# A change to a kernel

A Trainium2 kernel in Tile. Each change is traced through the code before it is run; then its result is given, and at the end why.

## The inputs

From the reference program:

~~~python
D_MODEL = 1024
BATCH = 1
SEQ = 512
DEPTH = 1
HEAD_DIM = 64
HEADS_PER_GROUP = 4
ATTN_PAIRS = ((128, 1), (512, 4), (2048, 16))
N_GROUPS = 3
N_ATTN_HEADS = N_GROUPS * HEADS_PER_GROUP
ATTN_WIDTH = N_ATTN_HEADS * HEAD_DIM
ATTN_OUT_WIDTH = HEADS_PER_GROUP * HEAD_DIM
ATTN_BLOCK = 128
ALIBI_MAX_EXP = 8.0
CONF_WIDTH = 768
CONF_KERNEL = 31
SC_WIDTH = 768
SC_KERNEL = 3
N_BRANCHES = 3
D_FF = 2816
FFN_KERNEL = 3
NORM_EPS = 1e-6
IN_WIDTHS = (ATTN_WIDTH, ATTN_WIDTH, ATTN_WIDTH, CONF_WIDTH, CONF_WIDTH, SC_WIDTH, SC_WIDTH, SC_WIDTH, N_BRANCHES * D_MODEL)
IN_WIDTH = 3 * ATTN_WIDTH + 2 * CONF_WIDTH + 3 * SC_WIDTH + N_BRANCHES * D_MODEL
kernel_name = 'hybrid_dilated_attn_conformer_shortconv_block'
_first_inputs = setup_inputs
_narrow_inputs = setup_inputs
~~~

The reference program's inputs, by name, type and shape:

~~~text
x: float32 [1, 512, 1024]
norm1_g: float32 [1, 1024]
w_in: float32 [1, 1024, 9216]
conf_dw_w: float32 [1, 31, 768]
conf_dw_b: float32 [1, 768]
conf_ln_g: float32 [1, 768]
conf_ln_b: float32 [1, 768]
w_conf_out: float32 [1, 768, 1024]
sc_dw_w: float32 [1, 3, 768]
w_sc_out: float32 [1, 768, 1024]
w_attn_out: float32 [1, 256, 1024]
w_o: float32 [1, 1024, 1024]
norm2_g: float32 [1, 1024]
w_up: float32 [1, 1024, 5632]
ffn_dw_w: float32 [1, 3, 5632]
w_down: float32 [1, 2816, 1024]
final_g: float32 [1024]
~~~

## The kernel

This version passes the check below.

~~~python
from collections import deque
from contextlib import ExitStack
import numpy as np
import concourse.bass as bass
import concourse.tile as tile
from concourse import mybir
from concourse._compat import with_exitstack
F32 = mybir.dt.float32
F32R = mybir.dt.float32r
AF = mybir.ActivationFunctionType
ALU = mybir.AluOpType
AX = mybir.AxisListType
P = 128
D = 1024
S = 512
KD = D // P
HEADS = 4
HD = 64
CONF = 768
KC = CONF // P
CONF_K = 31
DFF = 2816
KF = DFF // P
EPS = 1e-6
NEG = -1e30
N_HEADS_ALL = 12
UNIT = 8
N_UNITS = 1280
MID = 1
WARM, WIDE = 16, 256
EVERY = 1
RAW = 3
KEEP = 3
CONV = 1.4
GAP = 2
BUSY, FREE = 2.4, 2.7
G1, G2 = 0, 8
CW = 16
CB = CW + KC * CONF_K
LG = CB + KC
LB = LG + KC
SW = LB + KC
FW = SW + KC * 3
NPAR = FW + 2 * KF * 3
BRANCHES = (("w_sc_out", 2, KC), ("w_attn_out", 0, 2), ("w_conf_out", 1, KC))
def weight_units():
    aw = CONF // P
    a0, g0 = 18, 18 + aw
    b0, c0, x0 = 30, 36, 42
    gate0 = 48
    u = []
    for j in range(KC):
        for k in range(KD):
            u += [("w_in", k, a0 + j), ("w_in", k, g0 + j)]
    for g in range(3):
        for m in (0, 6):
            for p in range(2):
                u += [("w_in", k, m + 2 * g + p) for k in range(KD)]
        if g == 0:
            for k in range(KD):
                u += [("w_in", k, 12 + p) for p in range(2)]
    for k in range(KD):
        u += [("w_in", k, 14 + p) for p in range(4)]
    for j in range(KC):
        for m in (c0, x0, b0):
            u += [("w_in", k, m + j) for k in range(KD)]
    for name, br, n in BRANCHES:
        for s in range(KD + 1):
            if s < KD:
                u += [("w_in", k, gate0 + br * KD + s) for k in range(KD)]
            if s >= 1:
                u += [(name, k, s - 1) for k in range(n)]
    for j in range(KD):
        u += [("w_o", k, j) for k in range(KD)]
    for j in range(KF):
        for m in (j, KF + j):
            u += [("w_up", k, m) for k in range(KD)]
    for k in range(KF):
        u += [("w_down", k, c) for c in range(KD)]
    assert len(u) == N_UNITS
    return u
def score_bias():
    slopes = np.exp2(-8.0 * np.arange(1, N_HEADS_ALL + 1, dtype=np.float32) / np.float32(N_HEADS_ALL)).astype(np.float32)
    i = np.arange(P)
    out = np.zeros((4, P, 512), np.float32)
    q, k = i[:, None], np.arange(256)[None, :]
    steps = q + P - k
    ok = (steps >= 0) & (steps <= 128)
    for p in range(2):
        for h in range(2):
            b = np.where(ok, -(slopes[2 * p + h] * steps.astype(np.float32)), np.float32(NEG))
            out[p, :, h * 256 : (h + 1) * 256] = b
    s1 = i[:, None] - i[None, :]
    s2 = s1 // 4
    ok1 = (s1 >= 0) & (s1 <= 128)
    ok2 = (s1 >= 0) & (s2 <= 128) & (s1 % 4 == 0)
    for p in range(2):
        for h in range(2):
            b1 = np.where(ok1, -(slopes[4 + 2 * p + h] * (s1 * 4).astype(np.float32)), np.float32(NEG))
            b2 = np.where(ok2, -(slopes[8 + 2 * p + h] * (s2 * 16).astype(np.float32)), np.float32(NEG))
            out[2 + p, :, h * 256 : h * 256 + 128] = b1
            out[2 + p, :, h * 256 + 128 : (h + 1) * 256] = b2
    return out
def selector():
    s = np.zeros((4, 256), np.float32)
    for h in range(4):
        s[h, (h // 2) * 128 + (h % 2) * 64 : (h // 2) * 128 + (h % 2) * 64 + 64] = 1.0
    return s
@with_exitstack
def trunk(ctx: ExitStack, tc: tile.TileContext, xT, wts, par, bias, sel, ident, fg, out):
    nc = tc.nc
    cp = ctx.enter_context(tc.tile_pool(name="cp", bufs=1))
    wp = ctx.enter_context(tc.tile_pool(name="wp", bufs=3))
    tp = ctx.enter_context(tc.tile_pool(name="tp", bufs=56))
    sp = ctx.enter_context(tc.tile_pool(name="sp", bufs=2))
    kp = ctx.enter_context(tc.tile_pool(name="kp", bufs=8))
    pp = ctx.enter_context(tc.tile_pool(name="pp", bufs=8, space=bass.MemoryType.PSUM))
    V, A, T = nc.vector, nc.scalar, nc.tensor
    def t512(dt=F32, name="t", w=512):
        return tp.tile([P, w], dt, tag="t", name=name)
    def ps512(name="ps"):
        return pp.tile([P, 512], F32, tag="ps", name=name)
    chunks = {}
    def prep(c, load=((0, UNIT * P),), work=True):
        if c not in chunks:
            w32s[c] = wp.tile([P, UNIT * P], F32, tag="w32", name=f"w32_{c}", bufs=4)
            hi = wp.tile([P, UNIT * P], F32R, tag="whi", name=f"whi_{c}", bufs=WB)
            lo = wp.tile([P, UNIT * P], F32R, tag="wlo", name=f"wlo_{c}", bufs=WB)
            chunks[c] = (hi, lo)
        for a, b in load:
            nc.sync.dma_start(w32s[c][:, a:b], wts[c][:, a:b])
        if work:
            with ExitStack() as order:
                if c == 2:
                    for q in last:
                        order.enter_context(tc.issue_after(q))
                w_split(c, slice(0, UNIT * P))
    w32s = {}
    anchor = [None]
    def w_split(c, s):
        hi, lo = (q[:, s] for q in chunks[c])
        A.copy(hi, w32s[c][:, s])
        anchor[0] = V.tensor_tensor(out=lo, in0=w32s[c][:, s], in1=hi.bitcast(F32), op=ALU.subtract).ins
    WB = 4
    AHEAD = 2
    state = {"unit": 0, "prepped": 0}
    def take(n=1):
        u = state["unit"]
        c, o = divmod(u, UNIT)
        assert o + n <= UNIT
        while state["prepped"] <= min(c + AHEAD, N_UNITS // UNIT - 1):
            prep(state["prepped"])
            state["prepped"] += 1
        state["unit"] += n
        hi, lo = chunks[c]
        return hi[:, o * P : (o + n) * P], lo[:, o * P : (o + n) * P]
    def mm3(ps, w, x, first, last):
        T.matmul(ps, w[0], x[0], start=first, stop=False)
        T.matmul(ps, w[0], x[1], start=False, stop=False)
        T.matmul(ps, w[1], x[0], start=False, stop=last)
    zero = cp.tile([P, WIDE], F32R, name="zero")
    V.memset(zero.bitcast(F32), 0.0)
    warm = ps512("warm")
    for _ in range(WARM):
        T.matmul(warm[:, :WIDE], zero[:, :P], zero, start=True, stop=True)
    ones32 = cp.tile([P, P], F32, name="ones32")
    V.memset(ones32, 1.0)
    ones = cp.tile([P, P], F32R, name="ones")
    A.copy(ones, ones32)
    par_sb = cp.tile([P, NPAR], F32, name="par_sb")
    def pc(i):
        return par_sb[:, i : i + 1]
    xts = [t512(name=f"xT{k}") for k in range(KD)]
    prep(0, work=False, load=((0, 256),))
    nc.sync.dma_start(xts[0], xT[0])
    nc.sync.dma_start(par_sb[:, :CW], par[:, :CW])
    prep(0, work=False, load=((256, 1024),))
    for k in range(1, 4):
        nc.sync.dma_start(xts[k], xT[k])
    for h in range(2):
        prep(1, work=False, load=((h * 512, h * 512 + 512),))
        for k in range(4 + 2 * h, 6 + 2 * h):
            nc.sync.dma_start(xts[k], xT[k])
    nc.sync.dma_start(par_sb[:, CW:], par[:, CW:])
    state["prepped"] = 2
    ident_sb = cp.tile([P, P], F32, name="ident_sb")
    sel32 = cp.tile([4, 256], F32, name="sel32")
    sel_sb = cp.tile([4, 256], F32R, name="sel_sb")
    last = []
    def split(src, name, hi_scale=None, into=None):
        hi, lo = into or (t512(F32R, name + "h"), t512(F32R, name + "l"))
        if hi_scale is None:
            A.copy(hi, src)
            V.tensor_tensor(out=lo, in0=src, in1=hi.bitcast(F32), op=ALU.subtract)
        else:
            a = A.activation(hi, src, AF.Copy, scale=hi_scale)
            b = V.scalar_tensor_tensor(out=lo, in0=src, scalar=hi_scale, in1=hi.bitcast(F32), op0=ALU.mult, op1=ALU.subtract)
            last[:] = [a.ins, b.ins]
        return hi, lo
    def tt(out, a, b, op):
        V.tensor_tensor(out=out, in0=a, in1=b, op=op)
    def sumup(parts, name):
        acc = t512(name=name + "acc")
        tt(acc, parts[0], parts[1], ALU.add)
        for q in parts[2:]:
            tt(acc, acc, q, ALU.add)
        return split(acc, name + "s")
    def colsum(hi, lo, name):
        ps = ps512(name + "ps")
        T.matmul(ps, ones, hi, start=True, stop=False)
        T.matmul(ps, ones, lo, start=False, stop=True)
        return ps
    def rsqrt_of(ps, n, name):
        a = t512(name=name + "a")
        V.tensor_scalar(out=a, in0=ps, scalar1=1.0 / n, scalar2=EPS, op0=ALU.mult, op1=ALU.add)
        y = t512(name=name + "y")
        A.activation(y, a, AF.Sqrt)
        r = t512(name=name + "r")
        V.reciprocal(out=r, in_=y)
        A.activation(y, r, AF.Square)
        V.scalar_tensor_tensor(out=y, in0=y, scalar=-0.5, in1=a, op0=ALU.mult, op1=ALU.mult)
        V.scalar_tensor_tensor(out=r, in0=y, scalar=1.5, in1=r, op0=ALU.add, op1=ALU.mult)
        return r
    class Queue:
        def __init__(self):
            self.q = deque()
        def add(self, fn, cost=0.7):
            self.q.append((cost, fn))
        credit = 0.0
        def run(self, budget):
            self.credit += budget
            while self.q and self.credit > 0:
                cost, fn = self.q.popleft()
                with tc.issue_after(anchor[0]):
                    fn()
                self.credit -= cost
        def drain(self):
            self.run(1e9)
    due = {}
    now = [0]
    starts = deque()
    def later(n, fn):
        due.setdefault(now[0] + n, []).append(fn)
    def slot():
        now[0] += 1
        for fn in due.pop(now[0], ()):
            fn()
        if starts and now[0] % EVERY == 0:
            starts.popleft()()
        conv.run(BUSY if due else FREE)
    xg = []
    for k in range(KD):
        with ExitStack() as order:
            for q in last:
                order.enter_context(tc.issue_after(q))
            w_split(k // 4, slice(k % 4 * 256, (k % 4 + 1) * 256))
            xg.append(split(xts[k], f"xg{k}", pc(G1 + k)))
    box = {}
    def squares():
        sq = []
        for k in range(KD):
            q = t512(name=f"sq{k}")
            A.activation(q, xts[k], AF.Square)
            sq.append(q)
        return sumup(sq, "n1")
    def hn_of(k):
        def fn():
            y = t512(name=f"hy{k}")
            V.scalar_tensor_tensor(out=y, in0=xts[k], scalar=pc(G1 + k), in1=box["r1"], op0=ALU.mult, op1=ALU.mult)
            hn[k] = split(y, f"hn{k}")
        return fn
    hn = [None] * KD
    conv = Queue()
    apad = []
    cacc = [None] * KC
    def conf_in(j, between=None):
        pa, pg = ps512(f"pa{j}"), ps512(f"pg{j}")
        for k in range(KD):
            if between and k == MID:
                between()
            wa, wg = take(), take()
            mm3(pa, wa, xg[k], k == 0, k == KD - 1)
            mm3(pg, wg, xg[k], k == 0, k == KD - 1)
        return pa, pg
    def conf_gate(j, pa, pg):
        r1 = box["r1"]
        g = t512(name=f"cg{j}")
        tt(g, pg, r1, ALU.mult)
        A.activation(g, g, AF.Sigmoid)
        a = t512(name=f"ca{j}", w=512 + CONF_K - 1)
        V.memset(a[:, : CONF_K - 1], 0.0)
        av = a[:, CONF_K - 1 :]
        tt(av, pa, r1, ALU.mult)
        tt(av, av, g, ALU.mult)
        apad.append(a)
    def conv_tasks(j):
        def first():
            cacc[j] = t512(name=f"cc{j}")
            V.tensor_scalar(out=cacc[j], in0=apad[j][:, 0:512], scalar1=pc(CW + j * CONF_K), scalar2=pc(CB + j), op0=ALU.mult, op1=ALU.add)
        def tap(t):
            return lambda: V.scalar_tensor_tensor(
                out=cacc[j], in0=apad[j][:, t : t + 512], scalar=pc(CW + j * CONF_K + t), in1=cacc[j], op0=ALU.mult, op1=ALU.add
            )
        return [first] + [tap(t) for t in range(1, CONF_K)]
    conf = [None] * KC
    def ln_tasks():
        def mean_sum():
            parts = sumup(cacc, "lm")
            later(2, lambda: mean(parts))
        def mean(parts):
            ps = colsum(*parts, "lm")
            box["mu"] = t512(name="mu")
            A.activation(box["mu"], ps, AF.Copy, scale=1.0 / CONF)
            for i in range(2):
                later(1 + i, lambda i=i: centre(i))
        def centre(i):
            for j in range(3 * i, 3 * i + 3):
                tt(cacc[j], cacc[j], box["mu"], ALU.subtract)
                q = t512(name=f"lq{j}")
                A.activation(q, cacc[j], AF.Square)
                box[f"lq{j}"] = q
            if i == 1:
                later(1, var_sum)
        def var_sum():
            parts = sumup([box[f"lq{j}"] for j in range(KC)], "lv")
            later(2, lambda: var(parts))
        def var(parts):
            box["lr"] = rsqrt_of(colsum(*parts, "lv"), CONF, "lv")
            for i in range(2):
                later(1 + i, lambda i=i: done(i))
        def done(i):
            for j in range(3 * i, 3 * i + 3):
                tt(cacc[j], cacc[j], box["lr"], ALU.mult)
                y = t512(name=f"cy{j}")
                A.activation(y, cacc[j], AF.Silu, scale=pc(LG + j), bias=pc(LB + j))
                conf[j] = split(y, f"cf{j}")
        conv.add(mean_sum, 5)
    def perm(ap):
        return ap.rearrange("p (i c) -> p c i", c=4)
    def qk_tile(name, permuted):
        ps = ps512(name)
        for k in range(KD):
            mm3(ps, take(), hn[k], k == 0, k == KD - 1)
        hi, lo = t512(F32R, name + "h"), t512(F32R, name + "l")
        if permuted:
            v4 = lambda t: t.rearrange("p (c i) -> p c i", c=4)
            A.copy(v4(hi), perm(ps))
            tt(v4(lo), perm(ps), v4(hi.bitcast(F32)), ALU.subtract)
        else:
            A.copy(hi, ps)
            tt(lo, ps, hi.bitcast(F32), ALU.subtract)
        return hi, lo
    def k_blocks(name):
        hi, lo = (kp.tile([P, 1024], F32R, tag="kb", name=name + n) for n in "hl")
        v = lambda q, h: q[h * HD : (h + 1) * HD].rearrange("p (t h i) -> p t h i", t=4, h=2)
        for q in (hi, lo):
            for h in range(2):
                nc.gpsimd.memset(v(q.bitcast(F32), h)[:, :, 1 - h], 0.0)
        ps = ps512(name)
        for k in range(KD):
            mm3(ps, take(), hn[k], k == 0, k == KD - 1)
        for h in range(2):
            src = perm(ps[h * HD : (h + 1) * HD])
            A.copy(v(hi, h)[:, :, h], src)
            tt(v(lo, h)[:, :, h], src, v(hi.bitcast(F32), h)[:, :, h], ALU.subtract)
        return hi, lo
    vt = {}
    U = {}
    stats = {}
    def v_tiles(s, n):
        pss = [ps512(f"pv{s}{t}") for t in range(4)]
        for k in range(KD):
            wh, wl = take(n // P)
            for t in range(4):
                if s == 0:
                    xh, xl = (q[:, t * P : (t + 1) * P] for q in hn[k])
                else:
                    xh, xl = (perm(q)[:, t] for q in hn[k])
                o = pss[t][:, :n]
                T.matmul(o, xh, wh, start=k == 0, stop=False)
                T.matmul(o, xl, wh, start=False, stop=False)
                T.matmul(o, xh, wl, start=False, stop=k == KD - 1)
            if k % (2 if s else 4) == 1 and k < KD - 1:
                slot()
        for t in range(4):
            ps = pss[t]
            hi, lo = t512(F32R, f"v{s}{t}h"), t512(F32R, f"v{s}{t}l")
            A.copy(hi[:, :n], ps[:, :n])
            tt(lo[:, :n], ps[:, :n], hi[:, :n].bitcast(F32), ALU.subtract)
            vt[s, t] = (hi, lo)
        slot()
    def block(s, t, p, qk, nm, l):
        n = 128 if (s == 0 and t == 0) else 256
        sc = t512(name=f"sc{s}{t}{p}")
        scv = sc[:, : 2 * n].rearrange("p (h k) -> p h k", h=2)
        bv = bias_sb[2 * s + p].rearrange("p (h k) -> p h k", h=2)[:, :, 256 - n :]
        qs = slice(t * P, (t + 1) * P)
        def scores(o, x, y):
            T.matmul(o, x[0], y[0], start=True, stop=False)
            T.matmul(o, x[0], y[1], start=False, stop=False)
            T.matmul(o, x[1], y[0], start=False, stop=True)
        if s == 0:
            q, k = qk[0]
            ks = slice(max(t - 1, 0) * P, (t + 1) * P)
            for h in range(2):
                ps = ps512(f"psc{s}{t}{p}{h}")
                rows = slice(h * HD, (h + 1) * HD)
                scores(ps[:, :n], [x[rows, qs] for x in q[p]], [x[rows, ks] for x in k[p]])
                V.scalar_tensor_tensor(out=scv[:, h], in0=ps[:, :n], scalar=HD**-0.5, in1=bv[:, h], op0=ALU.mult, op1=ALU.add)
        else:
            ps = ps512(f"psc{s}{t}{p}")
            for g, (q, k) in enumerate(qk):
                o = ps.rearrange("p (h g i) -> p g h i", h=2, g=2)[:, g]
                scores(o, [x[:, qs] for x in q[p]], [x[:, t * 256 : (t + 1) * 256] for x in k[p]])
            V.scalar_tensor_tensor(out=sc, in0=ps, scalar=HD**-0.5, in1=bias_sb[2 * s + p], op0=ALU.mult, op1=ALU.add)
        c0 = t * 4 + p * 2
        V.tensor_reduce(out=nm[:, c0 : c0 + 2], in_=scv, op=ALU.max, axis=AX.X, negate=True)
        for h in range(2):
            A.activation(scv[:, h], scv[:, h], AF.Exp, bias=nm[:, c0 + h : c0 + h + 1], accum_out=l[:, c0 + h : c0 + h + 1])
        later(GAP, lambda: block_t(s, t, p, n, sc, scv))
    def block_t(s, t, p, n, sc, scv):
        pt = ps512(f"pt{s}{t}{p}")
        nb = n // P
        for h in range(2):
            for b in range(nb):
                T.transpose(pt[:, (b * 2 + h) * P : (b * 2 + h + 1) * P], scv[:, h, b * P : (b + 1) * P], ident_sb)
        w = nb * 256
        hi, lo = t512(F32R, f"pth{s}{t}{p}"), t512(F32R, f"ptl{s}{t}{p}")
        A.copy(hi[:, :w], pt[:, :w])
        tt(lo[:, :w], pt[:, :w], hi[:, :w].bitcast(F32), ALU.subtract)
        later(1, lambda: block_v(s, t, p, nb, hi, lo))
    def block_v(s, t, p, nb, hi, lo):
        po = ps512(f"po{s}{t}{p}")
        for b in range(nb):
            if s == 0:
                vv, co = vt[0, max(t - 1, 0) + b], p * P
            else:
                vv, co = vt[1, t], b * 256 + p * P
            vh, vl = (q[:, co : co + P] for q in vv)
            bs = slice(b * 256, (b + 1) * 256)
            T.matmul(po[:, :256], vh, hi[:, bs], start=b == 0, stop=False)
            T.matmul(po[:, :256], vh, lo[:, bs], start=False, stop=False)
            T.matmul(po[:, :256], vl, hi[:, bs], start=False, stop=b == nb - 1)
        for h in range(2):
            rows = slice(h * HD, (h + 1) * HD)
            if s == 0:
                A.copy(U[s, p][rows, t * P : (t + 1) * P], po[rows, h * P : (h + 1) * P])
            else:
                A.copy(perm(U[s, p][rows])[:, t], po[rows, h * P : (h + 1) * P])
        if (s, t, p) == (1, 3, 1):
            later(1, combine_rows)
    def attn_tasks(s, qk):
        nm = sp.tile([P, 16], F32, tag=f"nm{s}", name=f"nm{s}")
        l = sp.tile([P, 16], F32, tag=f"l{s}", name=f"l{s}")
        stats[s] = (nm, l)
        for p in range(2):
            U[s, p] = t512(name=f"U{s}{p}")
        for t in range(4):
            for p in range(2):
                starts.append(lambda t=t, p=p: block(s, t, p, qk, nm, l))
    oT = [None, None]
    def combine_rows():
        rows = {}
        for i, nm in enumerate(("m", "l")):
            for s in range(2):
                ps = ps512(f"st{nm}{s}")
                for t in range(4):
                    T.transpose(ps[0:4, t * P : (t + 1) * P], stats[s][i][:, t * 4 : (t + 1) * 4], ident_sb)
                r = t512(name=f"row{nm}{s}")[0:4]
                if s == 0:
                    A.copy(r, ps[0:4])
                else:
                    A.copy(perm(r), ps[0:4].rearrange("p (c i) -> p c i", c=4))
                rows[nm, s] = r
        mn = t512(name="mn")[0:4]
        tt(mn, rows["m", 0], rows["m", 1], ALU.min)
        e = {}
        den = t512(name="den")[0:4]
        for s in range(2):
            d = rows["m", s]
            tt(d, mn, d, ALU.subtract)
            A.activation(d, d, AF.Exp)
            e[s] = d
            tt(rows["l", s], rows["l", s], d, ALU.mult)
        tt(den, rows["l", 0], rows["l", 1], ALU.add)
        V.reciprocal(out=den, in_=den)
        f = {}
        for s in range(2):
            tt(e[s], e[s], den, ALU.mult)
            hi, lo = t512(F32R, f"fh{s}")[0:4], t512(F32R, f"fl{s}")[0:4]
            A.copy(hi, e[s])
            tt(lo, e[s], hi.bitcast(F32), ALU.subtract)
            f[s] = (hi, lo)
        for p in range(2):
            later(3 + p, lambda p=p: combine_out(f, p))
    def combine_out(f, p):
        if True:
            for s in range(2):
                ps = ps512(f"F{s}{p}")
                T.matmul(ps, sel_sb[:, p * P : (p + 1) * P], f[s][0], start=True, stop=False)
                T.matmul(ps, sel_sb[:, p * P : (p + 1) * P], f[s][1], start=False, stop=True)
                tt(U[s, p], ps, U[s, p], ALU.mult)
            tt(U[0, p], U[0, p], U[1, p], ALU.add)
            oT[p] = split(U[0, p], f"oT{p}")
    short = [None] * KC
    def sc_in(j):
        pt = []
        for n in "cxb":
            ps = ps512(f"p{n}{j}")
            for k in range(KD):
                mm3(ps, take(), hn[k], k == 0, k == KD - 1)
            slot()
            pt.append(ps)
            if n == "c":
                c = t512(name=f"sc_c{j}")
                A.copy(c, ps)
            elif n == "x":
                tt(c, ps, c, ALU.mult)
                y = t512(name=f"sc_y{j}")
                A.activation(y, c, AF.Copy, scale=pc(SW + 3 * j + 2))
                for t in (1, 0):
                    d = 2 - t
                    V.scalar_tensor_tensor(
                        out=y[:, d:], in0=c[:, : 512 - d], scalar=pc(SW + 3 * j + t), in1=y[:, d:], op0=ALU.mult, op1=ALU.add
                    )
            else:
                tt(y, ps, y, ALU.mult)
                short[j] = split(y, f"sh{j}")
    got = {}
    def factors():
        box["r1"] = rsqrt_of(colsum(*parts, "n1"), D, "n1")
        for i in range(2):
            conf_gate(i, *got[i])
    for j in range(KC):
        got[j] = conf_in(j, factors if j == 2 else None)
        if j == 0:
            parts = squares()
        if j < 2:
            continue
        conf_gate(j, *got[j])
        for k in {2: (0, 1), 3: (2, 3, 4), 4: (5, 6, 7), 5: ()}[j]:
            hn_of(k)()
        if j % 2 == 1:
            for i in (0, 2) if j == 3 else (4,):
                for a, b in zip(conv_tasks(i), conv_tasks(i + 1)):
                    conv.add(a)
                    conv.add(b)
        conv.run(CONV)
    ln_tasks()
    nc.sync.dma_start(ident_sb, ident)
    nc.sync.dma_start(sel32, sel)
    A.copy(sel_sb, sel32)
    bias_sb = []
    for i in range(4):
        t = t512(name=f"bias{i}")
        nc.sync.dma_start(t, bias[i])
        bias_sb.append(t)
    def qk_pair(g):
        out = []
        for m in "qk":
            o = []
            for p in range(2):
                o.append(k_blocks(f"kb{g}{p}") if m == "k" and g else qk_tile(f"{m}{g}{p}", g > 0))
                slot()
            out.append(o)
        return out
    qk0 = qk_pair(0)
    v_tiles(0, 256)
    attn_tasks(0, [qk0])
    qk12 = [qk_pair(1), qk_pair(2)]
    v_tiles(1, 512)
    attn_tasks(1, qk12)
    for j in range(KC):
        sc_in(j)
    mixed = [None] * KD
    def gate(j, br):
        ps = ps512(f"gt{j}{br}")
        for k in range(KD):
            mm3(ps, take(), hn[k], k == 0, k == KD - 1)
        g = t512(name=f"sg{j}{br}")
        A.activation(g, ps, AF.Sigmoid)
        return g
    def merge(j, br, g):
        ps = ps512(f"mo{j}{br}")
        x = {0: oT, 1: conf, 2: short}[br]
        assert None not in x
        for k in range(len(x)):
            mm3(ps, take(), x[k], k == 0, k == len(x) - 1)
        tt(g, ps, g, ALU.mult)
        if mixed[j] is None:
            mixed[j] = g
        else:
            tt(mixed[j], mixed[j], g, ALU.add)
        if br == BRANCHES[-1][1]:
            mixed[j] = split(mixed[j], f"mx{j}")
    for _, br, n in BRANCHES:
        for s in range(KD + 1):
            if s < KD:
                g = gate(s, br)
                slot()
            if s >= 1:
                merge(s - 1, br, before)
                if n > 2:
                    slot()
            before = g
    assert not due
    xr = []
    for k in range(KD):
        t = t512(name=f"xr{k}")
        nc.sync.dma_start(t, xT[k])
        xr.append(t)
    xg2 = []
    sq2 = []
    x1 = []
    for j in range(KD):
        ps = ps512(f"wo{j}")
        for k in range(KD):
            mm3(ps, take(), mixed[k], k == 0, k == KD - 1)
        tt(xr[j], ps, xr[j], ALU.add)
        x1.append(xr[j])
        xg2.append(split(xr[j], f"xh{j}", pc(G2 + j)))
        q = t512(name=f"s2{j}")
        A.activation(q, xr[j], AF.Square)
        sq2.append(q)
        if j == 1:
            acc2 = t512(name="acc2")
            tt(acc2, sq2[0], sq2[1], ALU.add)
        elif j > 1:
            tt(acc2, acc2, q, ALU.add)
    h2 = [None] * KD
    x1t = [[None, None] for _ in range(4)]
    n2s = split(acc2, "n2s")
    def norm2():
        hi, lo = n2s
        ps = ps512("n2ps")
        T.matmul(ps, ones, hi, start=True, stop=False)
        T.matmul(ps, ones, lo, start=False, stop=True)
        box["r2"] = rsqrt_of(ps, D, "n2")
    def h2_of(k):
        y = t512(name=f"h2y{k}")
        V.scalar_tensor_tensor(out=y, in0=x1[k], scalar=pc(G2 + k), in1=box["r2"], op0=ALU.mult, op1=ALU.mult)
        h2[k] = split(y, f"h2{k}")
    def x1_rows(t, hf):
        ps = ps512(f"xt{t}{hf}")
        for i in range(4):
            T.transpose(ps[:, i * P : (i + 1) * P], x1[hf * 4 + i][:, t * P : (t + 1) * P], ident_sb)
        o = t512(name=f"x1t{t}{hf}")
        A.copy(o, ps)
        x1t[t][hf] = o
    ff = [None] * KF
    def up_mm(j, m, x):
        ps = ps512(f"up{m}{j}")
        for k in range(KD):
            mm3(ps, take(), x[k], k == 0, k == KD - 1)
        return ps
    def up_conv(j, m, ps, raw):
        w = FW + 3 * (m * KF + j)
        c = t512(name=f"uc{m}{j}")
        if raw:
            u = t512(name=f"uu{m}{j}")
            tt(u, ps, box["r2"], ALU.mult)
            ps = u
        A.activation(c, ps, AF.Copy, scale=pc(w + 2))
        for t in (1, 0):
            d = 2 - t
            V.scalar_tensor_tensor(out=c[:, d:], in0=ps[:, : 512 - d], scalar=pc(w + t), in1=c[:, d:], op0=ALU.mult, op1=ALU.add)
        return c
    def f_split(k):
        if k < 8:
            both = kp.tile([P, 1024], F32R, tag="kb", name=f"fb{k}")
            parts[k] = split(ff[k], None, into=(both[:, :512], both[:, 512:]))
        else:
            parts[k] = split(ff[k], f"fh{k}")
    parts = {}
    for j in range(KF):
        raw = j < RAW
        pss = []
        for m in range(2):
            pss.append(up_mm(j, m, xg2 if raw else h2))
            if j == m == 0:
                norm2()
                for k in range(KD):
                    h2_of(k)
        cs = [up_conv(j, m, pss[m], raw) for m in range(2)]
        A.activation(cs[0], cs[0], AF.Silu)
        f = t512(name=f"ff{j}")
        tt(f, cs[0], cs[1], ALU.mult)
        ff[j] = f
        if j == KF - 2:
            for k in range(3):
                f_split(k)
        if RAW <= j < RAW + 8:
            x1_rows((j - RAW) // 2, (j - RAW) % 2)
    fg_sb = [t512(name=f"fg{h}") for h in range(2)]
    for h in range(2):
        nc.sync.dma_start(fg_sb[h], fg[:, h * 512 : (h + 1) * 512].broadcast_to([P, 512]))
    base = state["unit"] // UNIT
    def wd(k):
        c = base + k
        while state["prepped"] <= min(c + AHEAD, N_UNITS // UNIT - 1):
            prep(state["prepped"])
            state["prepped"] += 1
        return chunks[c]
    acc = {}
    def down(k, t, halves=(0, 1)):
        fh, fl = (q[:, t * P : (t + 1) * P] for q in parts[k])
        for h in halves:
            if k == 0:
                acc[t, h] = ps512(f"dn{t}{h}")
            o = acc[t, h]
            wh, wl = (q[:, h * 512 : (h + 1) * 512] for q in wd(k))
            T.matmul(o, fh, wh, start=k == 0, stop=False)
            T.matmul(o, fl, wh, start=False, stop=False)
            T.matmul(o, fh, wl, start=False, stop=k == KF - 1)
    def rows_of(t, sums):
        a = sp.tile([P, 1], F32, tag="fa", name=f"fa{t}")
        r = sp.tile([P, 1], F32, tag="fr", name=f"fr{t}")
        z = sp.tile([P, 1], F32, tag="fz", name=f"fz{t}")
        tt(a, sums[0], sums[1], ALU.add)
        V.tensor_scalar(out=a, in0=a, scalar1=1.0 / D, scalar2=EPS, op0=ALU.mult, op1=ALU.add)
        A.activation(z, a, AF.Sqrt)
        V.reciprocal(out=r, in_=z)
        tt(z, r, r, ALU.mult)
        V.scalar_tensor_tensor(out=z, in0=z, scalar=-0.5, in1=a, op0=ALU.mult, op1=ALU.mult)
        V.scalar_tensor_tensor(out=r, in0=z, scalar=1.5, in1=r, op0=ALU.add, op1=ALU.mult)
        return r
    def residual(t, h):
        q = x1t[t][h]
        tt(q, acc[t, h], q, ALU.add)
        ss = sp.tile([P, 1], F32, tag=f"ss{h}", name=f"ss{t}{h}")
        junk = t512(name=f"jk{t}{h}")
        A.activation(junk, q, AF.Square, accum_out=ss)
        return ss
    def finish(t, sums):
        y = x1t[t]
        nc.gpsimd.tensor_tensor(out=y[0], in0=y[0], in1=fg_sb[0], op=ALU.mult)
        r = rows_of(t, sums)
        V.scalar_tensor_tensor(out=y[1], in0=y[1], scalar=r, in1=fg_sb[1], op0=ALU.mult, op1=ALU.mult)
        A.activation(y[0], y[0], AF.Copy, scale=r)
        for h in range(2):
            nc.sync.dma_start(out[t * P : (t + 1) * P, h * 512 : (h + 1) * 512], y[h])
    for k in range(3, KF):
        f_split(k)
    for t in ((0, 1), (2, 3)):
        for k in range(2):
            for i in t:
                down(k, i)
    for k in range(2, KF - KEEP):
        for t in range(4):
            down(k, t)
    for t in range(4):
        sums = []
        for h in range(2):
            for k in range(KF - KEEP, KF):
                down(k, t, (h,))
            sums.append(residual(t, h))
        finish(t, sums)
def pack_weights(a):
    mats = {n: a[n][0] for n in ("w_in", "w_conf_out", "w_sc_out", "w_attn_out", "w_o", "w_up", "w_down")}
    units = weight_units()
    out = np.empty((N_UNITS // UNIT, P, UNIT, P), np.float32)
    for i, (m, k, c) in enumerate(units):
        out[i // UNIT, :, i % UNIT, :] = mats[m][k * P : (k + 1) * P, c * P : (c + 1) * P]
    return out.reshape(N_UNITS // UNIT, P, UNIT * P)
def pack_params(a):
    def rows(v):
        return np.asarray(v).reshape(-1, P).T
    def taps(w):
        k, c = w.shape
        return np.transpose(w.reshape(k, c // P, P), (2, 1, 0)).reshape(P, -1)
    cols = [
        rows(a["norm1_g"][0]),
        rows(a["norm2_g"][0]),
        taps(a["conf_dw_w"][0]),
        rows(a["conf_dw_b"][0]),
        rows(a["conf_ln_g"][0]),
        rows(a["conf_ln_b"][0]),
        taps(a["sc_dw_w"][0]),
        taps(a["ffn_dw_w"][0]),
    ]
    return np.ascontiguousarray(np.concatenate(cols, axis=1))
def kernel(**inputs):
    import concourse.bacc as bacc
    from concourse.bass_utils import run_bass_kernel_spmd
    a = {k: np.asarray(v) for k, v in inputs.items()}
    arrays = {
        "xT": np.ascontiguousarray(a["x"][0].T).reshape(KD, P, S),
        "wts": pack_weights(a),
        "par": pack_params(a),
        "bias": score_bias(),
        "sel": selector(),
        "ident": np.eye(P, dtype=np.float32),
        "fg": np.ascontiguousarray(a["final_g"]).reshape(1, D),
    }
    nc = bacc.Bacc("TRN2", target_bir_lowering=False, num_devices=1)
    args = [nc.dram_tensor(n, v.shape, F32, kind="ExternalInput").ap() for n, v in arrays.items()]
    out = nc.dram_tensor("out", (S, D), F32, kind="ExternalOutput").ap()
    with tile.TileContext(nc) as tc:
        trunk(tc, *args, out)
    r = run_bass_kernel_spmd(nc, [arrays], core_ids=[0])
    return r.results[0]["out"].reshape(1, S, D)
~~~

## The check

Each version is built for the chip and then run in the instruction-level simulator with its race detector on. The run must end, and the outputs must be finite and agree with the reference within bounds. A version can fail by a data race, a semaphore race, a deadlock, NaN or inf, wrong values, a read of memory that it has not written, or a refusal by the build. The simulator fills memory that was never written with NaN and refuses most reads of bytes that still belong to an earlier tile. Tile gives a tile its slot at its first write; tiles of one tag take their slots in the order in which the code first writes them, while other ready work may be reordered; a deadlock over slots is found when the kernel is built.

## Change 1, to the kernel above

~~~diff
--- before.py
+++ after.py
@@ -26,6 +26,7 @@
 N_HEADS_ALL = 12
 UNIT = 8
 N_UNITS = 1280
+QUAD = ("r11", "s1", "s2", "r12", "s3", "s4", "r22")
 MID = 1
 WARM, WIDE = 16, 256
 EVERY = 1
@@ -34,6 +35,7 @@
 CONV = 1.4
 GAP = 2
 BUSY, FREE = 2.4, 2.7
+QFREE = 1.4
 G1, G2 = 0, 8
 CW = 16
 CB = CW + KC * CONF_K
@@ -43,6 +45,19 @@
 FW = SW + KC * 3
 NPAR = FW + 2 * KF * 3
 BRANCHES = (("w_sc_out", 2, KC), ("w_attn_out", 0, 2), ("w_conf_out", 1, KC))
+def quad_units(name, pairs):
+    return [(name, 2 * i + odd, p[f]) for f, odd in ((0, 0), (0, 1), (1, 0), (1, 1)) for p in pairs for i in range(KD // 2)]
+def plan():
+    steps = [("n", c) for c in range(48)]
+    c = 48
+    for _, _, n in BRANCHES:
+        for q in range(2):
+            steps += [(kind, c) for kind in QUAD]
+            c += 4
+            steps += [("n", c + i) for i in range(n // 2)]
+            c += n // 2
+    steps += [("n", i) for i in range(c, N_UNITS // UNIT)]
+    return steps
 def weight_units():
     aw = CONF // P
     a0, g0 = 18, 18 + aw
@@ -65,11 +80,10 @@
         for m in (c0, x0, b0):
             u += [("w_in", k, m + j) for k in range(KD)]
     for name, br, n in BRANCHES:
-        for s in range(KD + 1):
-            if s < KD:
-                u += [("w_in", k, gate0 + br * KD + s) for k in range(KD)]
-            if s >= 1:
-                u += [(name, k, s - 1) for k in range(n)]
+        for q in range(2):
+            c = gate0 + br * KD + 4 * q
+            u += quad_units("w_in", [(c, c + 1), (c + 2, c + 3)])
+            u += [(name, k, 4 * q + i) for i in range(4) for k in range(n)]
     for j in range(KD):
         u += [("w_o", k, j) for k in range(KD)]
     for j in range(KF):
@@ -114,44 +128,88 @@
     tp = ctx.enter_context(tc.tile_pool(name="tp", bufs=56))
     sp = ctx.enter_context(tc.tile_pool(name="sp", bufs=2))
     kp = ctx.enter_context(tc.tile_pool(name="kp", bufs=8))
-    pp = ctx.enter_context(tc.tile_pool(name="pp", bufs=8, space=bass.MemoryType.PSUM))
+    psum = ctx.enter_context(ExitStack())
+    banks = {"ps": psum.enter_context(tc.tile_pool(name="pp", bufs=8, space=bass.MemoryType.PSUM))}
     V, A, T = nc.vector, nc.scalar, nc.tensor
     def t512(dt=F32, name="t", w=512):
         return tp.tile([P, w], dt, tag="t", name=name)
     def ps512(name="ps"):
-        return pp.tile([P, 512], F32, tag="ps", name=name)
+        return banks["ps"].tile([P, 512], F32, tag="ps", name=name)
+    steps = plan()
     chunks = {}
-    def prep(c, load=((0, UNIT * P),), work=True):
+    w32s = {}
+    quarters = {}
+    anchor = [None]
+    def w_tile(c, name):
+        return wp.tile([P, UNIT * P], F32, tag="w32", name=f"{name}_{c}", bufs=W32)
+    def w_load(c, i, load=((0, UNIT * P),)):
+        if c not in w32s:
+            w32s[c] = w_tile(c, "w32")
+        for a, b in load:
+            nc.sync.dma_start(w32s[c][:, a:b], wts[i][:, a:b])
+        return w32s[c]
+    def w_source(c):
+        kind, i = steps[c]
+        if c in w32s:
+            return
+        if kind == "n":
+            w_load(c, i)
+            return
+        def quarter(n):
+            t = w_tile(c, n)
+            nc.sync.dma_start(t, wts[i + ("r11", "r12", "r21", "r22").index(n)])
+            quarters[i, n] = t
+            return t
+        q = lambda n: quarters[i, n]
+        sub = lambda o, a, b: V.tensor_tensor(out=o, in0=a, in1=b, op=ALU.subtract)
+        if kind in ("r11", "r12"):
+            t = quarter(kind)
+        elif kind == "s1":
+            a, b = quarter("r21"), quarter("r22")
+            t = quarters[i, "s"] = w_tile(c, "s")
+            V.tensor_tensor(out=t, in0=a, in1=b, op=ALU.add)
+        elif kind == "s2":
+            t = q("s")
+            sub(t, t, q("r11"))
+        elif kind == "s3":
+            t = q("r11")
+            sub(t, t, q("r21"))
+        elif kind == "s4":
+            t = q("r12")
+            sub(t, t, q("s"))
+        else:
+            t = q("r22")
+        w32s[c] = t
+    def w_parts(c):
         if c not in chunks:
-            w32s[c] = wp.tile([P, UNIT * P], F32, tag="w32", name=f"w32_{c}", bufs=4)
-            hi = wp.tile([P, UNIT * P], F32R, tag="whi", name=f"whi_{c}", bufs=WB)
-            lo = wp.tile([P, UNIT * P], F32R, tag="wlo", name=f"wlo_{c}", bufs=WB)
-            chunks[c] = (hi, lo)
-        for a, b in load:
-            nc.sync.dma_start(w32s[c][:, a:b], wts[c][:, a:b])
-        if work:
+            chunks[c] = tuple(wp.tile([P, UNIT * P], F32R, tag="w" + n, name=f"w{n}_{c}", bufs=WB) for n in ("hi", "lo"))
+        return chunks[c]
+    def w_split(c, s):
+        hi, lo = (q[:, s] for q in w_parts(c))
+        A.copy(hi, w32s[c][:, s])
+        anchor[0] = V.tensor_tensor(out=lo, in0=w32s[c][:, s], in1=hi.bitcast(F32), op=ALU.subtract).ins
+    WB = 3
+    W32 = 6
+    AHEAD = 2
+    state = {"step": 0, "block": 0, "prepped": 0}
+    def ahead(c):
+        while state["prepped"] <= min(c + AHEAD, len(steps) - 1):
+            p = state["prepped"]
+            w_source(p)
             with ExitStack() as order:
-                if c == 2:
+                if p == 2:
                     for q in last:
                         order.enter_context(tc.issue_after(q))
-                w_split(c, slice(0, UNIT * P))
-    w32s = {}
-    anchor = [None]
-    def w_split(c, s):
-        hi, lo = (q[:, s] for q in chunks[c])
-        A.copy(hi, w32s[c][:, s])
-        anchor[0] = V.tensor_tensor(out=lo, in0=w32s[c][:, s], in1=hi.bitcast(F32), op=ALU.subtract).ins
-    WB = 4
-    AHEAD = 2
-    state = {"unit": 0, "prepped": 0}
+                w_split(p, slice(0, UNIT * P))
+            if p + 1 < len(steps):
+                w_source(p + 1)
+            state["prepped"] += 1
     def take(n=1):
-        u = state["unit"]
-        c, o = divmod(u, UNIT)
+        c, o = state["step"], state["block"]
         assert o + n <= UNIT
-        while state["prepped"] <= min(c + AHEAD, N_UNITS // UNIT - 1):
-            prep(state["prepped"])
-            state["prepped"] += 1
-        state["unit"] += n
+        ahead(c)
+        state["block"] = (o + n) % UNIT
+        state["step"] += (o + n) // UNIT
         hi, lo = chunks[c]
         return hi[:, o * P : (o + n) * P], lo[:, o * P : (o + n) * P]
     def mm3(ps, w, x, first, last):
@@ -171,14 +229,14 @@
     def pc(i):
         return par_sb[:, i : i + 1]
     xts = [t512(name=f"xT{k}") for k in range(KD)]
-    prep(0, work=False, load=((0, 256),))
+    w_load(0, 0, ((0, 256),))
     nc.sync.dma_start(xts[0], xT[0])
     nc.sync.dma_start(par_sb[:, :CW], par[:, :CW])
-    prep(0, work=False, load=((256, 1024),))
+    w_load(0, 0, ((256, 1024),))
     for k in range(1, 4):
         nc.sync.dma_start(xts[k], xT[k])
     for h in range(2):
-        prep(1, work=False, load=((h * 512, h * 512 + 512),))
+        w_load(1, 1, ((h * 512, h * 512 + 512),))
         for k in range(4 + 2 * h, 6 + 2 * h):
             nc.sync.dma_start(xts[k], xT[k])
     nc.sync.dma_start(par_sb[:, CW:], par[:, CW:])
@@ -242,12 +300,14 @@
     def later(n, fn):
         due.setdefault(now[0] + n, []).append(fn)
     def slot():
+        slot_(0)
+    def slot_(free):
         now[0] += 1
         for fn in due.pop(now[0], ()):
             fn()
         if starts and now[0] % EVERY == 0:
             starts.popleft()()
-        conv.run(BUSY if due else FREE)
+        conv.run(free or (BUSY if due else FREE))
     xg = []
     for k in range(KD):
         with ExitStack() as order:
@@ -526,6 +586,77 @@
             else:
                 tt(y, ps, y, ALU.mult)
                 short[j] = split(y, f"sh{j}")
+    HALF = S // 2
+    def x_sums(y, k):
+        x = {n: tuple(q[:, h * HALF : (h + 1) * HALF] for q in hn[2 * k + i]) for n, i, h in (("b11", 0, 0), ("b21", 1, 0), ("b22", 1, 1))}
+        b11, b12, b21, b22 = (y[i][:, h * HALF : (h + 1) * HALF] for i in range(2) for h in range(2))
+        hi, lo = (kp.tile([P, 4 * HALF], F32R, tag="kb", name=f"xs{k}{n}") for n in "hl")
+        G = nc.gpsimd
+        for g in range(2):
+            t = t512(name=f"xt{k}{g}")
+            u, v = t[:, :HALF], t[:, HALF:]
+            if g == 0:
+                G.tensor_tensor(out=u, in0=b12, in1=b11, op=ALU.subtract)
+                G.tensor_tensor(out=v, in0=b22, in1=u, op=ALU.subtract)
+                t2 = v
+            else:
+                G.tensor_tensor(out=u, in0=b22, in1=b12, op=ALU.subtract)
+                G.tensor_tensor(out=v, in0=b21, in1=t2, op=ALU.subtract)
+            o = slice(g * S, (g + 1) * S)
+            A.copy(hi[:, o], t)
+            G.tensor_tensor(out=lo[:, o], in0=t, in1=hi[:, o].bitcast(F32), op=ALU.subtract)
+        for i, n in enumerate(("t1", "t2", "t3", "t4")):
+            x[n] = tuple(q[:, i * HALF : (i + 1) * HALF] for q in (hi, lo))
+        return x
+    def hn_sums(k):
+        y = []
+        for i in range(2):
+            t = t512(name=f"hs{k}{i}")
+            hi, lo = hn[2 * k + i]
+            nc.gpsimd.tensor_tensor(out=t, in0=hi.bitcast(F32), in1=lo.bitcast(F32), op=ALU.add)
+            y.append(t)
+        xs[k] = x_sums(y, k)
+    xs = [None] * (KD // 2)
+    def quad(x, name, done):
+        def product(bank, n, fresh=False):
+            assert state["block"] == 0
+            c = state["step"]
+            ahead(c)
+            state["step"] += 1
+            hi, lo = chunks[c]
+            for p in range(2):
+                o = bank[:, p * HALF : (p + 1) * HALF]
+                for k in range(KD // 2):
+                    b = slice((p * 4 + k) * P, (p * 4 + k + 1) * P)
+                    xh, xl = x[k][n]
+                    T.matmul(o, hi[:, b], xh, start=fresh and p == k == 0, stop=False, skip_group_check=True)
+                    T.matmul(o, hi[:, b], xl, start=False, stop=False, skip_group_check=True)
+                    T.matmul(o, lo[:, b], xh, start=False, stop=k == KD // 2 - 1, skip_group_check=True)
+        a = ps512(name + "a")
+        product(a, "b11", True)
+        b = banks["qb"].tile([P, S], F32, tag="qb", name=name + "b")
+        if not box.get("marked"):
+            T.matmul(b, zero[:, :P], hn[0][0], start=True, stop=True)
+            box["marked"] = True
+        A.copy(b, a)
+        c = banks["qc"].tile([P, S], F32, tag="qc", name=name + "c")
+        product(c, "t1", True)
+        p5 = t512(name=name + "p")
+        A.copy(p5, c)
+        slot_(QFREE)
+        product(b, "t2")
+        tt(c, b, p5, ALU.add)
+        product(a, "b21")
+        done(0, 0, a)
+        slot_(QFREE)
+        product(b, "t3")
+        tt(p5, b, p5, ALU.add)
+        done(1, 1, p5)
+        product(c, "b22")
+        done(0, 1, c)
+        slot_(QFREE)
+        product(b, "t4")
+        done(1, 0, b)
     got = {}
     def factors():
         box["r1"] = rsqrt_of(colsum(*parts, "n1"), D, "n1")
@@ -572,14 +703,16 @@
     attn_tasks(1, qk12)
     for j in range(KC):
         sc_in(j)
+        if j >= 3:
+            hn_sums(j - 3)
     mixed = [None] * KD
-    def gate(j, br):
-        ps = ps512(f"gt{j}{br}")
-        for k in range(KD):
-            mm3(ps, take(), hn[k], k == 0, k == KD - 1)
-        g = t512(name=f"sg{j}{br}")
-        A.activation(g, ps, AF.Sigmoid)
-        return g
+    def gates(q, br):
+        g = [[t512(name=f"sg{q}{br}{p}{f}") for f in range(2)] for p in range(2)]
+        def done(f, h, src):
+            for p in range(2):
+                A.activation(g[p][f][:, h * HALF : (h + 1) * HALF], src[:, p * HALF : (p + 1) * HALF], AF.Sigmoid)
+        quad(xs, f"gt{q}{br}", done)
+        return [g[p][f] for p in range(2) for f in range(2)]
     def merge(j, br, g):
         ps = ps512(f"mo{j}{br}")
         x = {0: oT, 1: conf, 2: short}[br]
@@ -593,16 +726,18 @@
             tt(mixed[j], mixed[j], g, ALU.add)
         if br == BRANCHES[-1][1]:
             mixed[j] = split(mixed[j], f"mx{j}")
+    psum.close()
+    for n, bufs in (("ps", 6), ("qb", 1), ("qc", 1)):
+        banks[n] = ctx.enter_context(tc.tile_pool(name=n, bufs=bufs, space=bass.MemoryType.PSUM))
+    hn_sums(KD // 2 - 1)
     for _, br, n in BRANCHES:
-        for s in range(KD + 1):
-            if s < KD:
-                g = gate(s, br)
-                slot()
-            if s >= 1:
-                merge(s - 1, br, before)
+        for q in range(2):
+            g = gates(q, br)
+            slot()
+            for i in range(4):
+                merge(4 * q + i, br, g[i])
                 if n > 2:
                     slot()
-            before = g
     assert not due
     xr = []
     for k in range(KD):
@@ -694,13 +829,11 @@
     fg_sb = [t512(name=f"fg{h}") for h in range(2)]
     for h in range(2):
         nc.sync.dma_start(fg_sb[h], fg[:, h * 512 : (h + 1) * 512].broadcast_to([P, 512]))
-    base = state["unit"] // UNIT
+    base = state["step"]
+    assert state["block"] == 0
     def wd(k):
-        c = base + k
-        while state["prepped"] <= min(c + AHEAD, N_UNITS // UNIT - 1):
-            prep(state["prepped"])
-            state["prepped"] += 1
-        return chunks[c]
+        ahead(base + k)
+        return chunks[base + k]
     acc = {}
     def down(k, t, halves=(0, 1)):
         fh, fl = (q[:, t * P : (t + 1) * P] for q in parts[k])
~~~

### Trace

1. The hunks, in order.
- `QUAD`, `QFREE`, `quad_units`, `plan`: a step table over weight chunks, 7 steps for every 4 gate chunks.
- `weight_units`: gate and merge unit order changes.
- PSUM: pool `pp` (8 banks) moves onto a closable `psum` stack; `ps512` reads `banks["ps"]`.
- `prep` becomes `w_load`, `w_source`, `w_parts`, `w_split`, `ahead`. Tag `w32` gets 6 buffers, `whi` and `wlo` get 3 each. `take` counts steps and blocks.
- The opening loads use `w_load`; `slot` takes an optional budget.
- `x_sums`, `hn_sums`, `quad`: GpSimd sums, tiles of tag `kb`, PSUM banks `qb` and `qc`.
- `hn_sums(j - 3)` runs in the short-convolution loop. `gates` replaces `gate`. `psum.close()` is followed by pools ps=6, qb=1, qc=1. The merge loop is reshaped.
- The tail: `base` is a step and `wd` calls `ahead`.

2. Do the chunk numbers agree? Before the gates: 96 conformer units, 96+16+32 for q/k/v, and 144 short-convolution units give 384, or 48 chunks. `plan` starts its quads at c=48. `quad_units` gives 4·2·4 = 32 units, four chunks. The merges give 4n units, n/2 chunks: 3, 1 and 3. `plan` adds the same, and `product` asserts block 0. Agreement.

3. Is the seven-product algebra right? Chunk order is (f, odd), so r11, r12, r21, r22 are output parity by contraction parity. The sources give s1 = r21+r22, s2 = s1−r11, s3 = r11−r21, s4 = r12−s2. The operands are t1 = b12−b11, t2 = b22−t1, t3 = b22−b12, t4 = b21−t2.
- Bank a: r11·b11 + r12·b21 = C11, `done(0, 0, a)`.
- Bank b: P1 + s2·t2, then + s3·t3, then + r22·t4 = C21, `done(1, 0, b)`.
- Bank c: b + p5, then + s4·b22 = C12.
- p5: b + P5 after t3 = C22.
Block (p*4+k) matches `for p in pairs for i`, and `g[p][f]` is column 4q+2p+f. The values are right.

4. Could an in-place source overwrite a quarter too early? `w_source(p + 1)` stands after `w_split(p)`, so S1 is split before `sub(t, t, q("r11"))`. r11 has been split and read by s2 before s3 alters it. r12 is split before s4. The tracked reads order these writes.

5. Do the written-bits carry the seeds? In a and c only the p==k==0 matmul has start. It clears the whole bank, and the second half's first write finds clear bits and overwrites, which the Trainium skill's PSUM page describes. `tt(c, b, p5, ALU.add)` then rewrites c with its bits set, so b22 accumulates. Bank b is seeded by `A.copy(b, a)`; the one `marked` matmul covers all 512 columns and 128 partitions, qb has a single bank, and no later start touches it, so the bits remain set. Each VectorE instruction has one PSUM input. GpSimd touches only SBUF here.

6. Can the `kb` tiles be obtained? k_blocks makes 8 tiles for groups 1 and 2. The eight s=1 blocks start one per slot after `attn_tasks(1, qk12)`; sc_in gives three slots each, so the eighth starts in j=2. `hn_sums(0)` comes at j=3. All readers of the old tiles are already in the code. The four pairs use 8 tiles, all read before `f_split` needs the tag.

7. Does tag `w32` suffice? A quad takes r11, r21, r22, s, r12: five tiles. The next ordinary step takes a sixth. The one after that can take r21's slot, whose last reader is the s3 subtract, earlier in the code. It closes. SBUF totals are equal: 4+4+4 before, 6+3+3 now, all of 4 KiB.

8. Do `whi` and `wlo` with 3 suffice in the step-by-step part? `ahead(c)` splits up to c+2, needing the slot of c−1, whose matmuls have been written already. Fine for `take` and `product`.

9. And in the tail? The order is down(0,0), down(0,1), down(1,0), down(1,1), then down(0,2), down(0,3), down(1,2), down(1,3). At down(1,0), `ahead(base+1)` splits base+3. The three slots hold base, base+1 and base+2, so base+3 waits for the release of base, whose last reader is down(0,3). That alone is no cycle if down(0,3) can run, because it needs no later chunk.

10. Can down(0,3) run? `if k == 0: acc[t, h] = ps512(...)` makes one bank per (t, h): 4·2 = 8 accumulators. `ps512` now draws from `banks["ps"]`, replaced by `("ps", 6)`. Is that pool widened again before the tail? The printed hunks after `assert not due` change only `base` and `wd`; qb and qc stay on `ctx`, and `psum.close()` concerns only the old pool. So the tag has 6 slots for 8 tiles.
- acc[0,0], [0,1], [1,0], [1,1], [2,0], [2,1] take six slots once earlier tiles are released.
- acc[3,0], first written in down(0,3), needs a seventh. The earliest release is acc[0,0], after `residual(0, 0)` reads it, which follows the matmuls down(21, 0, (0,)).

11. Could reordering rescue it by running the t=0 work ahead? Those matmuls need chunks up to base+21. Chunk base+3 needs the slot of base, released only after down(0,3). The cycle is: down(0,3) → slot of acc[0,0] → residual(0,0) → down(21,0) → chunk base+21, behind base+3 in tag order → release of base → down(0,3). No schedule breaks it.

12. Does the pool switch strand an older PSUM tile? Pending `later` callbacks allocate inside their own bodies and carry only SBUF tiles, so none does. `skip_group_check` is a builder option whose definition is not printed; nothing shows a refusal.

13. Weighing: algebra, written-bits, weight order and `kb` slots close. The eight live accumulators in six `ps` slots are certain on every schedule, and the build would find this slot cycle before any simulation. The forecast is a deadlock at the seventh accumulator, acc[3,0].

Verdict before the run: it deadlocks (chance of passing: 3 in 100).

### Result

The version deadlocked.

~~~text
DeadlockException: Deadlock detected!
Tile whi_159_7028 (needed by I-7030, InstTensorCopy from kernel.py::189) is waiting for a slot of tag 'whi' of pool 'wp' (bufs=3); all of that tag's slots are held by whi_156_6859, whi_157_6890, whi_158_7007.
Tile w32_165_7198 (needed by I-7199, InstDMACopy from kernel.py::149) is waiting for a slot of tag 'w32' of pool 'wp' (bufs=6); all of that tag's slots are held by w32_159_7011, w32_160_7032, w32_161_7078, w32_162_7108, w32_163_7138, w32_164_7168.
Tile dn30_7054 (needed by I-7055, InstMatmult from kernel.py::845) is waiting for a slot of tag 'ps' of pool 'ps' (bufs=6); all of that tag's slots are held by dn00_7006, dn01_7016, dn10_7020, dn11_7024, dn20_7046, dn21_7050.
If the tiles on a line above must be live at the same time, raise bufs= for their tag or give some of them another tag.
  line 931, in kernel: with tile.TileContext(nc) as tc:
~~~

## Trying a fix

Steps 10 and 11 found this: dn30 is acc[3,0], the seventh accumulator over bufs=6, and whi_159 is base+3 waiting for base, whi_156. A repair that keeps these eight sums live together must supply eight banks. Tags qb and qc hold two that nothing uses after the gates, so t == 3 can take them.

~~~diff
--- before.py
+++ after.py
@@ -840,5 +840,6 @@
         for h in halves:
             if k == 0:
-                acc[t, h] = ps512(f"dn{t}{h}")
+                n = ("qb", "qc")[h] if t == 3 else "ps"
+                acc[t, h] = banks[n].tile([P, 512], F32, tag=n, name=f"dn{t}{h}")
             o = acc[t, h]
             wh, wl = (q[:, h * 512 : (h + 1) * 512] for q in wd(k))
~~~

Six accumulators fill tag ps, and qb and qc give one slot each, so eight banks serve eight live sums. down(0,3) can then run, releasing whi_156 for chunk 159. No quad follows, so the start matmul in qb may clear its bits. The three kept chunks fit WB = 3. The remaining risk is a fault that only the simulation shows, in the seeded banks or the pool switch; the algebra and bits recount correctly. Chance of passing: 87 in 100.

The patched version passed the check.

The run confirms that eight banks for eight live accumulators break the cycle; the patched version was not run on a chip. The patch cures the fault and keeps the seven-product gates, the three-deep weight tags and the `qb` and `qc` banks. It gives up no part of the change, but the output and up projections still draw on six `ps` slots. Another place to mend is a pool switch after the merge loop that restores eight.

## Why change 1 failed

The rule comes from the stated check: a tile gets its slot at its first write, and a tag offers only `bufs` slots, so tiles that must be live together need as many slots. Before the change these lines were protected by `pp`, which kept `bufs=8` through the tail. `psum.close()` and `("ps", 6)` took that away, and no later line of the change gave the two banks back.

On a chip. The build stops while the instructions are being ordered, so no program exists and nothing reaches a chip.

The trace in hindsight. The forecast was right. Step 10 decided it by counting accumulators against slots, with steps 9 and 11 closing the cycle. The recount of the steps agrees: 48 + 42 + 14 precede the output projection, and 52 more give `base` 156, so base+21 is the last step, 177. Step 12 left `skip_group_check` open because its definition is not printed; the patched version keeps that code and passes, which settles it for the build. The same run bears out the values that steps 3 and 5 derived.

To carry over. When a change splits a PSUM pool into smaller tags for one phase, count the tiles that each later phase keeps live in the shrunken tag, and look for the line that gives the banks back.
